# A change to a kernel

A Trainium2 kernel in raw Bass. Each change is traced through the code before it is run; then its result is given, and at the end why.

## The inputs

From the reference program:

~~~python
D_MODEL = 1024
BATCH = 1
SEQ = 256
DEPTH = 1
GRID_W = 64
CTX_LEN = 256
D_MIX = D_MODEL
CONV_CH = D_MIX // 2
CONV_WIDTH = 31
N_HEADS = 8
HEAD_DIM = (D_MIX - CONV_CH) // N_HEADS
ATTN_W = N_HEADS * HEAD_DIM
NA_ROWS = 8
NA_COLS = 16
QB_W = 16
KB_W = 32
N_EXPERTS = 16
D_EXPERT = 2048
EC_FACTOR = 2
N_MOD = 6
EPS = 1e-6
NEG_INF = -1e30
W_IN_COLS = 2 * CONV_CH + 3 * ATTN_W
DEPTH_2 = 2
CHUNK = 64
Q_BLOCK = 128
N_A_LAYERS = DEPTH_2 // 2
N_B_LAYERS = DEPTH_2 - N_A_LAYERS
NEG = -1e30
A_HEADS = 16
A_HEAD_DIM = D_MODEL // A_HEADS
IDX_HEADS = 8
IDX_DIM = 64
TOPK_MAX = 256
A_IN_COLS = A_HEADS * A_HEAD_DIM + 2 * A_HEAD_DIM + IDX_HEADS * IDX_DIM + IDX_DIM + IDX_HEADS
N_BUCKETS = 32
MAX_DISTANCE = 128
B_HEADS = 16
QK_NOPE = 64
QK_ROPE = 32
QK_DIM = QK_NOPE + QK_ROPE
V_DIM = 64
KV_LORA = 256
Q_LORA = 384
ROPE_THETA = 10000.0
D_FF = 4 * D_MODEL
_drawn_inputs = setup_inputs
def setup_inputs(seed=0):
    out = dict(first_inputs(seed))
    for name, value in second_inputs(seed + 1).items():
        if name != "x":
            out[name + "_2"] = value
    return out
def setup_inputs(seed=0):
    import zlib
    import numpy as np
    out = dict(_drawn_inputs(seed))
    spreads = {}
    factors = {'norm_mix_g': 3.491,
     'conv_b': 2.843,
     'conv_ln_g': 3.9,
     'conv_ln_b': 3.824,
     'rpb': 5.154,
     'norm_ffn_g': 2.805,
     'a_q_norm_2': 8.0,
     'a_k_norm_2': 8.0,
     'kv_norm_2': 8.0,
     'kv_lora_norm_2': 8.0,
     'k_norm_2': 8.0,
     'b_attn_norm_2': 8.0,
     'b_q_lora_norm_2': 8.0,
     'b_q_norm_2': 8.0}
    for name, (base, spread) in spreads.items():
        noise = np.random.default_rng([zlib.crc32(name.encode()), seed]).standard_normal(out[name].shape)
        drawn = base * np.exp(spread * noise) if base else spread * noise
        out[name] = jnp.asarray(drawn.astype(out[name].dtype))
    for name, factor in factors.items():
        out[name] = (out[name] * factor).astype(out[name].dtype)
    return out
~~~

## The kernel

This version passes the check below. Parts that the changes do not touch are left out, as marked.

~~~python
from contextlib import ExitStack
import numpy as np
import concourse.bass as bass
from concourse import mybir
F32 = mybir.dt.float32
F32R = mybir.dt.float32r
ALU = mybir.AluOpType
ACT = mybir.ActivationFunctionType
AX = mybir.AxisListType.X
P = 128
T = 256
NT = T // P
D = 1024
KD = D // P
EPS = 1e-6
NEG = -1e30
TAKEN = -3e38
GRID_W = 64
# ... lines 19 to 21 left out
NA_HEADS = 8
NA_ROWS, NA_COLS = 8, 16
HD = 64
# ... lines 25 to 30 left out
HEADS = 16
IDX_HEADS = 8
N_TOP = T // 4
A_COLS = 1736
A_K, A_V, A_QI, A_KI, A_WI = 1024, 1088, 1152, 1664, 1728
N_BUCKETS = 32
REL = 2 * T - 1
QK_NOPE, QK_ROPE, QK_DIM = 64, 32, 96
# ... lines 39 to 41 left out
SLOT = 4096
# ... lines 43 to 46 left out
C_ID, C_TRI, C_ONE, C_IOTA, C_COL, C_CHK, C_COS, C_SIN, C_REV, C_CHR, C_END = (
    0, 128, 256, 384, 416, 480, 608, 672, 736, 864, 992)
V_C, V_CC, V_MIX, V_FFN, V_A, V_KV, V_B, V_MLP = 0, 8, 16, 24, 32, 40, 48, 56
V_CB, V_LG, V_LB, V_KVL, V_QL, V_AQ, V_AK, V_KN, V_QN, V_END = 72, 76, 80, 84, 86, 89, 90, 91, 92, 93
# ... lines 51 to 59 left out
    first = np.clip(qc - NA_COLS // 2, 0, GRID_W - NA_COLS)
# ... lines 61 to 83 left out
        self.fills, self.signals, self.at, self.last, self.marks = [0] * 8, [0] * 8, {}, 7, {}
    def add(self, name, chunk=None, among=range(8)):
# ... lines 86 to 88 left out
        self.last = b
        self.signals[b] += chunk is None
        self.at[name] = (b, self.fills[b], self.signals[b], chunk)
        self.fills[b] += 1
    def mark(self, name):
        self.marks[name] = list(self.fills)
    def bank(self, name):
        return self.at[name][0]
    def filled(self, name):
        b, _, n, chunk = self.at[name]
        return (self.full[b], n) if chunk is None else (self.chunk_used, chunk + 1)
    def fill_sem(self, name):
        return self.full[self.at[name][0]]
    def drain_sem(self, name):
        return self.free[self.at[name][0]]
    def wait_free(self, eng, name):
        b, n, _, _ = self.at[name]
        if n:
            eng.wait_ge(self.free[b], n)
    def wait_all_free(self, eng, mark, among=range(8)):
        for b, n in enumerate(self.marks[mark]):
            if n and b in among:
                eng.wait_ge(self.free[b], n)
class Link:
    def __init__(self, eng, sem):
        self.eng, self.sem, self.n, self.turn = eng, sem, 0, 0
# ... lines 115 to 122 left out
def two_blocks(nc, I, out, rel_scratch):
    ctx = ExitStack()
    with ctx:
        def sb(name, shape, dtype=F32, scope=ctx):
            return scope.enter_context(nc.sbuf_tensor(name, shape, dtype))
        sems = {}
        def sem(name):
            if name not in sems:
                sems[name] = ctx.enter_context(nc.semaphore(name))
            return sems[name]
        REGIONS = {"ring": [SLOTS, SLOT], "xn": [NT, D], "feat": [4096], "big": [6144], "mid": [4096], "low": [4096],
# ... lines 134 to 136 left out
        ring_r, xn_r, feat_r, big_r, mid_r, low_r, prob_r = (sb(n + "_parts", [P] + w, F32R) for n, w in REGIONS.items())
# ... lines 138 to 140 left out
        vT = sb("vT", [P, V_END])
# ... lines 142 to 152 left out
        bank = [ctx.enter_context(nc.psum_tensor(f"bank{b}", [P, 512], F32)) for b in range(8)]
        def cut(region, at, *shape):
            n = int(np.prod(shape))
            v = region[:, at:at + n]
            if len(shape) == 2:
                v = v.rearrange("p (a b) -> p a b", a=shape[0])
            if len(shape) == 3:
                v = v.rearrange("p (a b c) -> p a b c", a=shape[0], b=shape[1])
            return v
# ... lines 162 to 165 left out
        ident, tri, ones, reverse, chkmask_r = (con[:, c:c + P] for c in (C_ID, C_TRI, C_ONE, C_REV, C_CHR))
        iota, colmask, chkmask = con[:, C_IOTA:C_IOTA + CAP], con[:, C_COL:C_COL + GRID_W], con[:, C_CHK:C_CHK + P]
        eps, warm = stat(1), stat(1)
# ... lines 169 to 174 left out
        bias = cut(big, 0, NT, NA_HEADS, T)
# ... lines 176 to 181 left out
        xnf = xn[:, :, :].rearrange("p t d -> p (t d)")
# ... lines 183 to 186 left out
        pexp = [browf[:, 512 * i:512 * i + 512] for i in range(3)]
        pT = [cut(prob, 512 * i, 4, P) for i in range(4)]
# ... lines 189 to 194 left out
        def parts(region, at, *shape):
            n = int(np.prod(shape))
            return tuple(cut(region, at + i * n, *shape) for i in range(2))
# ... lines 198 to 205 stand in the diff
        score, work = browf[:, 1024:1280], browf[:, 1280:1536]
        hkv, hb = parts(feat_r, 0, KD, T), parts(mid_r, 0, KD, T)
        ckr, dq = cut(xnf, 0, NT, KV_LORA + QK_ROPE), cut(xnf, 576, NT, Q_LORA)
        ckvT, dqT = parts(low_r, 0, 2, T), parts(low_r, 1024, 3, T)
        kv = cut(mid, 0, NT, HEADS, 2 * HD)
        K3, Q3 = cut(big, 0, NT, HEADS, QK_DIM), cut(big, 3072, NT, HEADS, QK_DIM)
# ... lines 212 to 217 stand in the diff
            return w[:, a:b].rearrange("(k p) n -> p k n", p=P)
        w_mod, w_in, w_out = I["w_mod"][0], I["w_in"][0], I["w_out"][0]
        chunks = []
        def chunk(src):
# ... lines 222 to 237 left out
        FIRST_SPLIT = len(chunks)
        A_CUTS = [(1024, 1536), (1536, A_COLS), (0, 512), (512, 1024)]
        pa_c = [chunk(cols(I["a_w_in_2"][0], a, b)) for a, b in A_CUTS]
        wo2 = [chunk(cols(I["a_w_o_2"][0], 512 * n, 512 * (n + 1))) for n in range(2)]
        first_mlp = [len(chunks)]
# ... lines 243 to 246 left out
        wo3 = [chunk(cols(I["b_w_o_2"][0], 512 * n, 512 * (n + 1))) for n in range(2)]
# ... lines 248 to 278 left out
        def split_no(n):
            return early_split.index(n) if n < FIRST_EXP else len(early_split) + n - FIRST_SPLIT
# ... lines 281 to 285 left out
        def loaded(n, width):
            return place(n)[:, 0:width]
        def high(n, width):
            return ring_r[:, high_slot(n), 0:width]
        def low_part(n, width):
            return big_r[:, 0:width] if n == proj["k"] else ring_r[:, slot(n), 0:width]
        def split_as(n, k, width):
            return tuple(v(n, k * width).rearrange("p (k n) -> p k n", k=k) for v in (high, low_part))
        def width_of(n):
            return SLOT if chunks[n] is None else chunks[n].shape[1] * chunks[n].shape[2]
        slot_full = [sem(f"slot_full{s}") for s in range(SLOTS + len(extra))]
        chunk_used = sem("chunk_used")
        banks = Banks([sem(f"bank_full{b}") for b in range(8)], [sem(f"bank_free{b}") for b in range(8)], chunk_used)
        def group(*names, chunk=None, among=range(8)):
            for i, name in enumerate(names):
                banks.add(name, chunk if i == len(names) - 1 else None, among)
# ... lines 302 to 315 left out
        N_AT = 16
        MODS_AT = (2, 5, 8, 11)
        def attention_groups(pre, n, among=range(8), beside={}):
# ... lines 319 to 341 left out
        group(*(f"x2T{i}" for i in range(4)), "lg", "ab2", "affT", "mkT", "pos", among=range(4))
        banks.mark("experts")
# ... lines 344 to 354 stand in the diff
        group(*(f"bT{i}" for i in range(4)), among=range(6))
        group("ckr0", "ckr1", chunk=dkv_c)
        group("dq0", "dq1", chunk=dq_c)
        group("ckvT")
        group(*(f"ukv{t}{n}" for t in range(NT) for n in range(4)), chunk=ukv_c)
        group("dqT0", "dqT1")
# ... lines 361 to 367 stand in the diff
        def index_group(g):
            if g < 2:
# ... lines 370 to 400 stand in the diff
        def bk(name):
            return bank[banks.bank(name)]
# ... lines 403 to 410 left out
        top8 = stat(8)
        aff, mk, posm = (stat(NT * N_EXP).rearrange("p (t e) -> p t e", t=NT) for _ in range(3))
        lg_m, lg_s, lg_r = stat(NT), stat(NT), stat(NT)
        hs = [stat(NT * HEADS) for _ in range(3)]
        wis = stat(NT * IDX_HEADS).rearrange("p (t h) -> p t h", t=NT)
        at_m, at_s, at_r = (stat(8).rearrange("p (b h) -> p b h", b=4) for _ in range(3))
# ... lines 417 to 467 left out
        def _(pool):
# ... lines 469 to 473 left out
            def weights_low(n):
                width = width_of(n)
                pool.wait_ge(sem("w_high"), split_no(n) + 1)
                pool.tensor_tensor(low_part(n, width), loaded(n, width), high(n, width).bitcast(F32), ALU.subtract)\
                    .then_inc(sem("w_low_in"), 1)
# ... lines 479 to 488 left out
                pool.wait_ge(sem("w_high" if half else "a_high"), 1)
# ... lines 490 to 499 left out
            pool.dma_start(gfin, gf.to_broadcast([P, D])).then_inc(sem("ld_gfin"), 16)
            pool.wait_ge(sem("xf"), NT)
# ... lines 502 to 516 stand in the diff
            def rows(v, src, r):
# ... lines 518 to 558 left out
            act.wait_ge(sem("eps"), 1)
# ... lines 560 to 563 left out
            def weights_high(n, b=0):
                width = width_of(n)
                full, count = loads(n)
                act.wait_ge(full, b * (16 * 6 // RAW) + count)
                if last_user(n, high_slot(n)):
                    act.wait_ge(chunk_used, b * 6 + last_user(n, high_slot(n)))
                act.activation(high(n, width), loaded(n, width), ACT.Copy).then_inc(sem("w_high"), 1)
# ... lines 571 to 583 left out
                    .then_inc(sem("w_high" if half else "a_high"), 1)
# ... lines 585 to 613 left out
            def attend(pre, step, out, signal, last_exp=None):
                def exp(i):
                    _, n, heads = step(i)
                    act.wait_ge(sem(pre + "_max"), i + 1)
                    for h in range(heads):
                        last = act.activation(pexp[i % 3][:, h * n:(h + 1) * n], bk(f"{pre}S{i}")[:, h * n:(h + 1) * n],
                                              ACT.Exp, bias=at_m[:, i % 4, h:h + 1], accum_out=at_s[:, i % 4, h:h + 1])
                    last.then_inc(banks.drain_sem(f"{pre}S{i}"), 1)
                def output(i):
                    dst, src = out(i)
                    act.wait_ge(*banks.filled(f"{pre}O{i}"))
                    act.activation(dst, src, ACT.Copy).then_inc(signal(i), 1)
                exp(0)
                for i in range(N_AT):
# ... lines 628 to 631 left out
                    _, n, heads = step(i)
                    n = heads * n // P
                    act.wait_ge(*banks.filled(f"{pre}T{i}"))
                    act.activation(pT[i % 4][:, 0:n, :], bk(f"{pre}T{i}")[:, 0:n * P].rearrange("p (a b) -> p a b", a=n),
                                   ACT.Copy).then_inc(banks.drain_sem(f"{pre}T{i}"), 1)
# ... lines 637 to 642 stand in the diff
                    .then_inc(sem("ln_sd"), 1)
            attend("na", local_step, na_out, lambda i: banks.drain_sem(f"naO{i}"), conv_deviation)
            for i in range(2):
                act.wait_ge(*banks.filled(f"yT{i}"))
                for m in (2 * i, 2 * i + 1):
                    last = act.activation(mixT[:, m, :], bk(f"yT{i}")[:, (m % 2) * T:(m % 2 + 1) * T], ACT.Silu,
                                          bias=vT[:, V_LB + m:V_LB + m + 1], scale=vT[:, V_LG + m:V_LG + m + 1])
# ... lines 650 to 709 left out
            def project_out(i):
                a, b = A_CUTS[i]
                act.wait_ge(*banks.filled(f"pa{i}1"))
                act.activation(pa[:, 1, a:b], bk(f"pa{i}1")[:, 0:b - a], ACT.Copy).then_inc(banks.drain_sem(f"pa{i}1"), 1)
            def head_rms(name, n, scale, count):
# ... lines 715 to 738 stand in the diff
            mlp_units(0)
# ... lines 740 to 789 left out
            def heads_out(name, dst, v, pairs):
                for i in pairs:
                    act.wait_ge(*banks.filled(f"{name}{i}"))
                    act.activation(dst[0:QK_DIM, 2 * i:2 * i + 2, :],
                                   bk(f"{name}{i}")[0:QK_DIM, :].rearrange("p (a b) -> p a b", a=2), ACT.Copy,
# ... lines 795 to 802 stand in the diff
            mlp_units(1)
        @block.tensor
        def _(pe):
            def need(n, turn=0):
                full, count = loads(n)
# ... lines 808 to 810 left out
            def end(ins, name):
                ins.then_inc(chunk_used if banks.at[name][3] is not None else banks.fill_sem(name), 1)
# ... lines 813 to 824 left out
            def token_major(name, hT, w, n0, width):
# ... lines 826 to 829 left out
                end(last, name)
# ... lines 831 to 838 stand in the diff
                return pe.matmul(out, a[0], b[0], start=False, stop=stop, skip_group_check=True)
# ... lines 840 to 924 left out
            def attend(pre, step, scores, outputs, between=None):
                def score_group(i):
                    banks.wait_free(pe, f"{pre}S{i}")
                    _, n, heads = step(i)
                    for h in range(heads):
                        q, k = scores(i, h)
                        last = pe.matmul(bk(f"{pre}S{i}")[:, h * n:(h + 1) * n], q, k, start=True, stop=True)
                    end(last, f"{pre}S{i}")
                score_group(0)
                score_group(1)
                for i in range(N_AT + 1):
# ... lines 936 to 944 left out
                    if i:
                        pe.wait_ge(*drained(f"{pre}T{i - 1}"))
                        banks.wait_free(pe, f"{pre}O{i - 1}")
# ... lines 948 to 953 stand in the diff
# ... lines 954 to 1082 left out
            with pe.Fori(1, N_EXP) as e:
# ... lines 1084 to 1096 stand in the diff
            turn_tokens(pa[:, :, A_QI:A_KI], "qiT", 2, reverse)
            banks.wait_free(pe, "wi")
# ... lines 1099 to 1102 left out
            pe.wait_ge(sem("dup"), 1)
# ... lines 1104 to 1110 left out
            for g in range(6):
                t, n, heads = index_group(g)
                banks.wait_free(pe, f"ix{g}")
                for j, h in enumerate(heads):
                    p0 = HD * (h % 2)
# ... lines 1116 to 1127 stand in the diff
                    pe.wait_ge(sem("q_normed"), i // 2 + 1)
                banks.wait_free(pe, f"q2T{i}")
                for k in (2 * i, 2 * i + 1):
                    for t in range(NT):
                        c = (k % 2) * T + t * P
# ... lines 1133 to 1153 stand in the diff
                    n = mlp_chunk(layer, c, False)
# ... lines 1155 to 1221 left out
            for name, src, ready in (("k3T", K3, "k3"), ("q3T", Q3, "q3")):
                for i in range(8):
                    pe.wait_ge(sem(ready), 1 + (name == "q3T" and i >= 4))
                    banks.wait_free(pe, f"{name}{i}")
                    for j in range(2):
                        for t in range(NT):
# ... lines 1228 to 1249 stand in the diff
            mlp(1)
        @block.vector
        def _(dve):
            link = Link(dve, sem("dve_order"))
            def split(ap, a):
                return ap.rearrange("p (a b) -> p a b", a=a)
            def normed(name, dst, src, width, t):
                _, rs, rr = norms[name]
# ... lines 1258 to 1278 left out
            def weights_low(n, turn=0, part=0, of=1):
                width = width_of(n)
                cs = slice(width * part // of, width * (part + 1) // of)
                if part == 0:
                    dve.wait_ge(sem("w_high"), split_no(n) + 1 + turn)
                last = dve.tensor_tensor(low_part(n, width)[:, cs], loaded(n, width)[:, cs], high(n, width)[:, cs].bitcast(F32),
                                         ALU.subtract)
                if part == of - 1:
                    last.then_inc(sem("w_low"), 1)
            dve.memset(eps, EPS).then_inc(sem("eps"), 1)
# ... lines 1289 to 1291 left out
            dve.tensor_copy(vT[:, 0:V_MIX], bk("cvec")[:, 0:V_MIX]).then_inc(banks.drain_sem("cvec"), 1)
# ... lines 1293 to 1298 stand in the diff
            for t in range(NT):
                normed("rx", xn, x, D, t).then_inc(sem("rx_xn"), 1)
# ... lines 1301 to 1402 left out
            def attend(pre, step, add_biases, out=None, between=None):
                def maxima(i):
                    _, n, heads = step(i)
                    s = split(bk(f"{pre}S{i}")[:, 0:heads * n], heads)
                    dve.wait_ge(*banks.filled(f"{pre}S{i}"))
                    add_biases(i, s)
                    dve.tensor_reduce(at_m[:, i % 4, 0:heads], s, AX, ALU.max, negate=True).then_inc(sem(pre + "_max"), 1)
# ... lines 1410 to 1419 left out
                    dve.wait_ge(sem(pre + "_hi"), i + 1)
# ... lines 1421 to 1430 left out
                        between(i)
# ... lines 1432 to 1437 stand in the diff
                if i == TURN1 + 1:
# ... lines 1439 to 1487 left out
            for v in range(2):
                dve.tensor_copy(AB2[:, v, :].rearrange("p (i k) -> p k i", k=2),
                                bk("ab2")[:, 8 * v:8 * v + 8].rearrange("p (k i) -> p k i", k=2))\
# ... lines 1491 to 1499 stand in the diff
            dve.wait_ge(*banks.filled("affT"))
# ... lines 1501 to 1558 left out
            def project_out(i):
                a, b = A_CUTS[i]
                dve.wait_ge(*banks.filled(f"pa{i}0"))
# ... lines 1562 to 1583 stand in the diff
            last.then_inc(sem("dup"), 1)
            plain("qiT", qiT, 2)
            dve.wait_ge(*banks.filled("wi"))
            dve.tensor_scalar(wis, split(bk("wi")[:, 0:NT * IDX_HEADS], NT), IDX_HEADS ** -0.5, None, ALU.mult)\
                .then_inc(banks.drain_sem("wi"), 1)
            dve.wait_ge(*drained("wi"))
# ... lines 1590 to 1633 stand in the diff
                        dve.wait_ge(*banks.filled(f"{name}{t}{n}"))
# ... lines 1635 to 1754 left out
            for part in range(2):
# ... lines 1756 to 1769 left out
                def heads(v, n):
# ... lines 1771 to 1774 left out
                dve.tensor_tensor(qr, qr, rot, ALU.add).then_inc(sem("q3"), 1)
            for i in range(4, 8):
                dve.wait_ge(*banks.filled(f"q3T{i}"))
# ... lines 1778 to 1789 stand in the diff
        "w_out", "norm_ffn_g", "w_router", "w_gate", "w_up", "w_down", "norm_final_g", "rel_bias_2", "a_attn_norm_2",
# ... lines 1791 to 1811 left out
~~~

## The check

Each version is built for the chip and then run in the instruction-level simulator with its race detector on. The run must end, and the outputs must be finite and agree with the reference within bounds. A version can fail by a data race, a semaphore race, a deadlock, NaN or inf, wrong values, a read of memory that it has not written, or a refusal by the build. The simulator fills memory that was never written with NaN and refuses most reads of bytes that still belong to an earlier tile.

## Change 1, to the kernel above

~~~diff
--- before.py
+++ after.py
@@ -198,8 +198,9 @@
         hA2 = parts(feat_r, 0, KD, T)
         hx = [parts(feat_r, 0, KD, T), (cut(low_r, 0, KD, T), cut(mid_r, 2048, KD, T))]
         strips = cut(big, 0, HEADS, 384)
-        bias0 = cut(xnf, 0, HEADS, P)
-        pa, selm = cut(mid, 0, NT, A_COLS), cut(mid, 3472, NT, T)
+        ident_r = xn_r[:, 0, 0:P]
+        squares = cut(prob, 0, 2, NT, 512)
+        pa, selm, selm_r = cut(mid, 0, NT, A_COLS), cut(mid, 3472, NT, T), cut(mid_r, 3472, NT, T)
         qT2, qiT, kT2, kiT = cut(low, 0, KD, T), cut(low, 2048, 4, T), low[:, 3072:3328], low[:, 3328:3584]
         kdup, kidup = cut(low, 3584, NT, P), cut(low, 3840, NT, P)
         rel2 = [browf[:, 512 * i:512 * (i + 1)] for i in range(2)]
@@ -212,6 +213,7 @@
         q_squares, k_squares = cut(browf, 0, NT, HEADS // 2, QK_DIM), cut(prob, 0, NT * HEADS, QK_NOPE)
         kT3, qT3 = cut(low, 0, HEADS, T), cut(feat, 0, HEADS, T)
         boT = parts(big_r, 0, KD, T)
+        bo = cut(xnf, 0, NT, D)
         uT = [parts(prob_r, 0, 4, T), parts(big_r, 4096, 4, T), parts(xn_r[:, :, :].rearrange("p t d -> p (t d)"), 0, 4, T)]
         relu_sb = [browf[:, 512 * i:512 * (i + 1)] for i in range(2)]
         def cols(w, a, b):
@@ -344,11 +346,28 @@
         group(*(f"hT{i}" for i in range(4)), among=range(6))
         for i in range(2):
             group(f"pa{i}0", f"pa{i}1", chunk=pa_c[i])
-        group("qiT0", "qiT1", "wi", "kkT", "ix0", "ix1", "ix2", "ix3", "ix4", "ix5")
-        for i in range(2, 4):
-            group(f"pa{i}0", f"pa{i}1", chunk=pa_c[i])
-        group(*(f"q2T{i}" for i in range(4)))
-        attention_groups("sa", N_AT)
+        banks.mark("score")
+        SCORE = bank[7]
+        unscored = range(7)
+        group("pa20", among=unscored)
+        held_back = banks.bank("pa20")
+        group("qiT0", "qiT1", "wi", "kkT", "ix0", "ix1", "ix2", "ix3", "ix4", "ix5",
+              among=[b for b in unscored if b != held_back])
+        group("pa21", chunk=pa_c[2], among=unscored)
+        group("pa30", "pa31", chunk=pa_c[3], among=unscored)
+        group(*(f"q2T{i}" for i in range(4)), among=unscored)
+        def pair_groups(pre):
+            group(f"{pre}S0", f"{pre}S1")
+            for i in range(N_AT + 2):
+                if i + 2 < N_AT:
+                    group(f"{pre}S{i + 2}")
+                if i < N_AT:
+                    group(f"{pre}T{i}")
+                if 0 < i <= N_AT:
+                    group(f"{pre}O{i - 1}")
+                if i >= 3 and i % 2:
+                    group(f"{pre}X{(i - 3) // 2}")
+        pair_groups("sa")
         out_groups("ao", wo2)
         group(*(f"m0T{i}" for i in range(4)))
         banks.mark("mlp0")
@@ -361,7 +380,7 @@
         for n in range(2):
             group(*(f"uq{t}{2 * n + m}" for t in range(NT) for m in range(2)), chunk=uq_c[n])
         group(*(f"k3T{i}" for i in range(8)), *(f"q3T{i}" for i in range(8)))
-        attention_groups("la", N_AT)
+        pair_groups("la")
         out_groups("bo", wo3)
         group(*(f"m1T{i}" for i in range(4)))
         banks.mark("mlp1")
@@ -370,31 +389,26 @@
                 return 0, P, range(g, IDX_HEADS, 2)
             first = 4 * ((g - 2) // 2) + g % 2
             return 1, T, (first, first + 2)
-        def sparse_heads(i):
+        def pair_heads(i):
             first = 4 * (i % 8 // 2) + i % 2
             return slice(first, first + 3, 2)
+        def head_at(i, h):
+            return pair_heads(i).start + 2 * h
+        def pair_rows(j):
+            return slice(2 * (j % 4), 2 * (j % 4) + 2), slice(P * (j // 4), P * (j // 4 + 1))
         in_parts = [f"{g}{i}" for g, n in (("hT", 4), ("m0T", 4), ("bT", 4), ("bTq", 4)) for i in range(n)]
         in_parts += ["ckvT", "dqT0", "dqT1"] + [f"m1T{i}" for i in range(4)]
+        pool_split = [pa_c[3]] + wo2 + first_mlp[0:1] + wo3 + first_mlp[1:2]
         def hi_out(name):
             return sem("hi_out"), in_parts.index(name) + 1
         def local_step(i):
             return i // 8, 2 * T, 1
         def tile_step(i):
             return i // 8, P * (i // 8 + 1), 2
-        def pair_step(i):
-            return i % 2, P * (i % 2 + 1), 2
         def na_out(i):
             t, h = i // 8, i % 8
             p0 = HD * (h % 2)
             return (mixT[p0:p0 + HD, 4 + h // 2, t * P:(t + 1) * P][:, ::-1], bk(f"naO{i}")[p0:p0 + HD, 0:P])
-        def sa_out(i, part):
-            t, first = i // 8, sparse_heads(i).start
-            p0 = HD * (first % 2)
-            return (hA2[part][p0:p0 + HD, first // 2:first // 2 + 2, t * P:(t + 1) * P][:, :, ::-1],
-                    bk(f"saO{i}")[p0:p0 + HD, 0:T].rearrange("p (a b) -> p a b", a=2))
-        def la_out(i, part):
-            t = i % 2
-            return boT[part][:, i // 2, t * P:(t + 1) * P], bk(f"laO{i}")[:, 0:P]
         def drained(name):
             b, n, _, _ = banks.at[name]
             return banks.free[b], n + 1
@@ -502,15 +516,33 @@
             pool.wait_ge(sem("rel_saved"), 16)
             pool.dma_start(strips, bass.AP(rel_scratch.tensor, 0, [[1, P], [REL, HEADS], [1, 384]]))\
                 .then_inc(sem("ld_strips"), 16)
-            pool.wait_ge(sem("ld_strips"), 16)
-            for t in range(NT):
-                n = P * (t + 1)
-                pool.wait_ge(sem("selected"), t + 1)
-                b = strips[:, :, 0:n] if t else bias0
-                pool.tensor_tensor(b, strips[:, :, P * (1 - t):P * (1 - t) + n],
-                                   selm[:, t, 0:n].unsqueeze(1).to_broadcast([P, HEADS, n]), ALU.add).then_inc(sem("sa_bias"), 1)
-                if t == 0:
-                    pool.wait_ge(sem("sa_bias"), 1)
+            def split_low(n):
+                width = width_of(n) // 4
+                pool.wait_ge(sem("w_high"), split_no(n) + 1)
+                for part in range(4):
+                    cs = slice(width * part, width * (part + 1))
+                    last = pool.tensor_tensor(low_part(n, 4 * width)[:, cs], loaded(n, 4 * width)[:, cs],
+                                              high(n, 4 * width)[:, cs].bitcast(F32), ALU.subtract)
+                last.then_inc(sem("w_low_pool"), 1)
+            def heads_scaled(i):
+                at, n = A_CUTS[i][0], NT * HEADS // 2
+                pool.wait_ge(sem("q_scale"), i - 1)
+                for t in range(NT):
+                    h3 = pa[:, t, at:at + 512].rearrange("p (h d) -> p h d", d=HD)
+                    r = hs[2][:, n * (i - 2) + t * 8:n * (i - 2) + (t + 1) * 8]
+                    last = pool.tensor_tensor(h3, h3, r.unsqueeze(2).to_broadcast([P, 8, HD]), ALU.mult)
+                last.then_inc(sem("q_normed"), 1)
+            pool.wait_ge(sem("dup"), 1)
+            split_low(pa_c[3])
+            heads_scaled(2)
+            heads_scaled(3)
+            split_low(wo2[0])
+            split_low(wo2[1])
+            split_low(first_mlp[0])
+            pool.wait_ge(sem("q3"), 2)
+            split_low(wo3[0])
+            split_low(wo3[1])
+            split_low(first_mlp[1])
         @block.scalar
         def _(act):
             link = Link(act, sem("act_order"))
@@ -637,6 +669,41 @@
                     if i:
                         output(i - 1)
                 output(N_AT - 1)
+            def attend_pairs(pre, token_out, parts_out):
+                def exp(i):
+                    _, n, heads = tile_step(i)
+                    act.wait_ge(sem(pre + "_max"), i + 1)
+                    for h in range(heads):
+                        last = act.activation(pexp[i % 3][:, h * n:(h + 1) * n], bk(f"{pre}S{i}")[:, h * n:(h + 1) * n],
+                                              ACT.Exp, bias=at_m[:, i % 4, h:h + 1], accum_out=at_s[:, i % 4, h:h + 1])
+                    last.then_inc(banks.drain_sem(f"{pre}S{i}"), 1)
+                def output(i):
+                    act.wait_ge(*banks.filled(f"{pre}O{i}"))
+                    act.wait_ge(sem(pre + "_scale"), i + 1)
+                    for h in range(2):
+                        c = HD * head_at(i, h)
+                        last = act.activation(token_out[:, i // 8, c:c + HD], bk(f"{pre}O{i}")[:, HD * h:HD * (h + 1)], ACT.Copy,
+                                              scale=at_r[:, i % 4, h:h + 1])
+                    last.then_inc(banks.drain_sem(f"{pre}O{i}"), 1)
+                def high_out(j):
+                    rows, tokens = pair_rows(j)
+                    act.wait_ge(*banks.filled(f"{pre}X{j}"))
+                    act.activation(parts_out[0][:, rows, tokens],
+                                   bk(f"{pre}X{j}")[:, 0:T].rearrange("p (a b) -> p a b", a=2), ACT.Copy).then_inc(sem(pre + "_hi"), 1)
+                exp(0)
+                for i in range(N_AT):
+                    if i + 1 < N_AT:
+                        exp(i + 1)
+                    n = tile_step(i)[1] * 2 // P
+                    act.wait_ge(*banks.filled(f"{pre}T{i}"))
+                    act.activation(pT[i % 4][:, 0:n, :], bk(f"{pre}T{i}")[:, 0:n * P].rearrange("p (a b) -> p a b", a=n),
+                                   ACT.Copy).then_inc(banks.drain_sem(f"{pre}T{i}"), 1)
+                    if i:
+                        output(i - 1)
+                    if i >= 3 and i % 2:
+                        high_out((i - 3) // 2)
+                output(N_AT - 1)
+                high_out(7)
             def conv_deviation():
                 act.wait_ge(sem("ln_var"), 1)
                 act.activation(ln_sd, ln_mv.rearrange("p (t a) -> p t a", t=2)[:, :, 1], ACT.Sqrt, bias=eps)\
@@ -715,24 +782,42 @@
                 act.wait_ge(sem(name + "_ss"), count)
                 act.activation(hs[1][:, 0:n], hs[0][:, 0:n], ACT.Sqrt, bias=eps, scale=scale)\
                     .then_inc(sem(name + "_root"), 1)
+            def query_squares(i):
+                at = A_CUTS[i][0]
+                for t in range(NT):
+                    act.wait_ge(*banks.filled(f"pa{i}{t}"))
+                    act.activation(pa[:, t, at:at + 512], bk(f"pa{i}{t}")[:, :], ACT.Copy)
+                    act.activation(squares[:, i - 2, t, :], bk(f"pa{i}{t}")[:, :], ACT.Square)\
+                        .then_inc(banks.drain_sem(f"pa{i}{t}"), 1)
+            def query_root(i):
+                act.wait_ge(sem("q_ss"), i - 1)
+                n = NT * HEADS // 2
+                cs = slice(n * (i - 2), n * (i - 1))
+                act.activation(hs[1][:, cs], hs[0][:, cs], ACT.Sqrt, bias=eps, scale=1.0 / HD).then_inc(sem("q_root"), 1)
             project_out(0)
             project_out(1)
             head_rms("qk", NT, 1.0 / HD, 1)
+            act.activation(ident_r, ident, ACT.Copy).then_inc(sem("ident_r"), 1)
             weights_high(pa_c[3])
             for g in range(6):
+                if g == 4:
+                    query_squares(2)
                 act.wait_ge(*banks.filled(f"ix{g}"))
                 if g >= 2:
                     act.wait_ge(sem("ix_used"), g - 1)
                 act.activation(rel2[g % 2], bk(f"ix{g}")[:, :], ACT.Relu, scale=HD ** -0.5)\
                     .then_inc(banks.drain_sem(f"ix{g}"), 1)
-            for i in (2, 3):
-                if i == 2:
-                    weights_high(wo2[0])
-                project_out(i)
-                head_rms("qk", 16, 1.0 / HD, i)
+            query_root(2)
+            query_squares(3)
+            weights_high(wo2[0])
+            query_root(3)
             weights_high(wo2[1])
+            for i in range(4):
+                act.wait_ge(*banks.filled(f"q2T{i}"))
+                act.activation(qT2[:, 2 * i:2 * i + 2, :], bk(f"q2T{i}")[:, :].rearrange("p (a b) -> p a b", a=2), ACT.Copy,
+                               scale=vT[:, V_AQ:V_AQ + 1]).then_inc(banks.drain_sem(f"q2T{i}"), 1)
+            attend_pairs("sa", pa, hA2)
             weights_high(first_mlp[0])
-            attend("sa", tile_step, lambda i: sa_out(i, 0), lambda i: sem("sa_hi"))
             warm_root()
             rms("rm0", x, xn, D, residual_done("ao"))
             parts_high("m0T", hA2, v=V_MLP)
@@ -795,8 +880,8 @@
                                    scale=vT[0:QK_DIM, v:v + 1]).then_inc(banks.drain_sem(f"{name}{i}"), 1)
             heads_out("k3T", kT3, V_KN, range(8))
             heads_out("q3T", qT3, V_QN, range(4))
+            attend_pairs("la", bo, boT)
             weights_high(first_mlp[1])
-            attend("la", pair_step, lambda i: la_out(i, 0), lambda i: sem("la_hi"))
             warm_root()
             rms("rm1", x, xn, D, residual_done("bo"))
             parts_high("m1T", hA2, v=V_MLP + KD)
@@ -831,8 +916,10 @@
             def need_split(n, turn=0):
                 if n < FIRST_EXP:
                     pe.wait_ge(sem("w_low_in"), split_no(n) + 1)
+                elif n in pool_split:
+                    pe.wait_ge(sem("w_low_pool"), pool_split.index(n) + 1)
                 else:
-                    pe.wait_ge(sem("w_low"), n - FIRST_SPLIT + 1 + turn)
+                    pe.wait_ge(sem("w_low"), n - FIRST_SPLIT + 1 + turn - sum(m < n for m in pool_split))
             def split_product(out, a, b, start, stop):
                 pe.matmul(out, a[1], b[0], start=start, stop=False, skip_group_check=True)
                 pe.matmul(out, a[0], b[1], start=False, stop=False, skip_group_check=True)
@@ -948,6 +1035,42 @@
                         end(outputs(i - 1), f"{pre}O{i - 1}")
                     if between:
                         between(i)
+            def attend_pairs(pre, scores, outputs, token_out, order):
+                def score_group(i):
+                    banks.wait_free(pe, f"{pre}S{i}")
+                    scores(i)
+                def turn_out(j):
+                    rows, tokens = pair_rows(j)
+                    t = j // 4
+                    pe.wait_ge(*drained(f"{pre}O{8 * t + rows.stop - 1}"))
+                    banks.wait_free(pe, f"{pre}X{j}")
+                    for a in range(2):
+                        k = rows.start + a
+                        last = pe.transpose(bk(f"{pre}X{j}")[:, a * P:(a + 1) * P], token_out[:, t, k * P:(k + 1) * P], order)
+                    end(last, f"{pre}X{j}")
+                score_group(0)
+                score_group(1)
+                for i in range(N_AT + 2):
+                    if i + 2 < N_AT:
+                        score_group(i + 2)
+                    if i < N_AT:
+                        n = tile_step(i)[1]
+                        pe.wait_ge(*drained(f"{pre}S{i}"))
+                        banks.wait_free(pe, f"{pre}T{i}")
+                        for b in range(2 * n // P):
+                            last = pe.transpose(bk(f"{pre}T{i}")[:, b * P:(b + 1) * P], pexp[i % 3][:, b * P:(b + 1) * P], ident)
+                        end(last, f"{pre}T{i}")
+                    if 0 < i <= N_AT:
+                        pe.wait_ge(*drained(f"{pre}T{i - 1}"))
+                        banks.wait_free(pe, f"{pre}O{i - 1}")
+                        nb = tile_step(i - 1)[0] + 1
+                        for h in range(2):
+                            for b in range(nb):
+                                last = pe.matmul(bk(f"{pre}O{i - 1}")[:, HD * h:HD * (h + 1)], pT[(i - 1) % 4][:, h * nb + b, :],
+                                                 outputs(i - 1, h, b), start=(b == 0), stop=(b == nb - 1))
+                        end(last, f"{pre}O{i - 1}")
+                    if i >= 3 and i % 2:
+                        turn_out((i - 3) // 2)
             def na_scores(i, _):
                 h, p0 = i % 8, HD * (i % 2)
                 return qT1[p0:p0 + HD, h // 2, (i // 8) * P:(i // 8 + 1) * P], kT1[p0:p0 + HD, h // 2, :]
@@ -1084,13 +1207,14 @@
                 expert(e, FIRST_EXP + PER_EXP, (e - 1) * (16 * PER_EXP // SLOTS))
             turn_tokens(xn, "hT", ready="ra_xn")
             pe.wait_ge(*drained("hT3"))
-            def project(i):
+            def project(i, tiles=range(NT)):
                 a, b = A_CUTS[i]
                 need_split(pa_c[i])
-                for t in range(NT):
+                for t in tiles:
                     token_major_split(f"pa{i}{t}", hA2, split_as(pa_c[i], KD, b - a), t * P, b - a)
             project(0)
             project(1)
+            project(2, [0])
             for i in range(2):
                 for t in range(NT):
                     pe.wait_ge(*drained(f"pa{i}{t}"))
@@ -1116,12 +1240,20 @@
                     last = pe.matmul(bk(f"ix{g}")[:, j * n:(j + 1) * n], qiT[p0:p0 + HD, h // 2, t * P:(t + 1) * P],
                                      kiT[p0:p0 + HD, 0:n], start=True, stop=True)
                 end(last, f"ix{g}")
-            def sa_scores(i, h):
-                t, n = i // 8, P * (i // 8 + 1)
-                head = sparse_heads(i).start + 2 * h
-                p0 = HD * (head % 2)
-                return qT2[p0:p0 + HD, head // 2, t * P:(t + 1) * P], kT2[p0:p0 + HD, 0:n]
-            project(2)
+            def sa_scores(i):
+                t, n, _ = tile_step(i)
+                s = bk(f"saS{i}")
+                for h in range(2):
+                    hh = head_at(i, h)
+                    p0 = HD * (hh % 2)
+                    pe.matmul(s[:, h * n:(h + 1) * n], qT2[p0:p0 + HD, hh // 2, t * P:(t + 1) * P], kT2[p0:p0 + HD, 0:n],
+                              start=True, stop=False, skip_group_check=True)
+                if i % 8 == 0:
+                    pe.wait_ge(sem("selected"), t + 1)
+                end(pe.matmul(s[:, 0:2 * n].rearrange("p (a b) -> p a b", a=2), ident_r,
+                              selm_r[:, t, 0:n].unsqueeze(1).to_broadcast([P, 2, n]),
+                              start=False, stop=True, skip_group_check=True), f"saS{i}")
+            project(2, [1])
             project(3)
             for i in range(4):
                 if i % 2 == 0:
@@ -1133,21 +1265,18 @@
                         last = pe.transpose(bk(f"q2T{i}")[:, c:c + P], pa[:, t, k * P:(k + 1) * P], reverse)
                 end(last, f"q2T{i}")
             pe.wait_ge(*drained("q2T3"))
-            def sa_outputs(i):
-                nb = i // 8 + 1
-                for b in range(nb):
-                    last = pe.matmul(sa_out(i, 0)[1], pa[:, b, A_V:A_V + HD], pT[i % 4][:, b:b + nb + 1:nb, :],
-                                     start=(b == 0), stop=(b == nb - 1))
-                return last
-            attend("sa", tile_step, sa_scores, sa_outputs)
-            for i in range(N_AT):
-                pe.wait_ge(*drained(f"saO{i}"))
-            def out_product(names, cs, hT):
-                for t in range(NT):
+            pe.wait_ge(sem("ident_r"), 1)
+            def sa_values(i, h, b):
+                return pa[:, b, A_V:A_V + HD]
+            attend_pairs("sa", sa_scores, sa_values, pa, reverse)
+            def out_product(names, cs, hT, pre):
+                for t in range(NT):
+                    for j in range(4 * t, 4 * t + 4):
+                        pe.wait_ge(*drained(f"{pre}X{j}"))
                     for n, c in enumerate(cs):
                         need_split(c)
                         token_major_split(f"{names}{t}{n}", hT, split_as(c, KD, 512), t * P, 512)
-            out_product("ao", wo2, hA2)
+            out_product("ao", wo2, hA2, "sa")
             def mlp(layer):
                 n0 = 2 * N_FC * layer
                 def up(c, turn=0, turn_n=0):
@@ -1228,22 +1357,19 @@
                             c = j * T + t * P
                             last = pe.transpose(bk(f"{name}{i}")[0:QK_DIM, c:c + P], src[:, t, 2 * i + j, :], ident)
                     end(last, f"{name}{i}")
-            def la_scores(i, h):
-                t, n, hh = i % 2, P * (i % 2 + 1), 2 * (i // 2) + h
-                return qT3[0:QK_DIM, hh, t * P:(t + 1) * P], kT3[0:QK_DIM, hh, 0:n]
-            def la_outputs(i):
-                nb = i % 2 + 1
-                for b in range(nb):
-                    for h in range(2):
-                        last = pe.matmul(bk(f"laO{i}")[HD * h:HD * h + HD, 0:P], kv[:, b, 2 * (i // 2) + h, HD:],
-                                         pT[i % 4][:, h * nb + b, :], start=(b == 0), stop=(b == nb - 1))
-                return last
+            def la_scores(i):
+                t, n, _ = tile_step(i)
+                for h in range(2):
+                    hh = head_at(i, h)
+                    last = pe.matmul(bk(f"laS{i}")[:, h * n:(h + 1) * n], qT3[0:QK_DIM, hh, t * P:(t + 1) * P],
+                                     kT3[0:QK_DIM, hh, 0:n], start=True, stop=True)
+                end(last, f"laS{i}")
+            def la_values(i, h, b):
+                return kv[:, b, head_at(i, h), HD:]
             pe.wait_ge(*drained("k3T7"))
             pe.wait_ge(*drained("q3T7"))
-            attend("la", pair_step, la_scores, la_outputs)
-            for i in range(N_AT):
-                pe.wait_ge(*drained(f"laO{i}"))
-            out_product("bo", wo3, boT)
+            attend_pairs("la", la_scores, la_values, bo, ident)
+            out_product("bo", wo3, boT, "la")
             turn_tokens(xn, "m1T", ready="rm1_xn")
             pe.wait_ge(*drained("m1T3"))
             banks.wait_all_free(pe, "mlp1")
@@ -1293,6 +1419,7 @@
             dve.wait_ge(*banks.filled("vT"))
             dve.tensor_copy(vT[:, V_MIX:], bk("vT")[:, V_MIX:V_END]).then_inc(banks.drain_sem("vT"), 1)
             dve.wait_ge(*drained("vT"))
+            dve.tensor_scalar(vT[:, V_AQ:V_AQ + 1], vT[:, V_AQ:V_AQ + 1], HD ** -0.5, None, ALU.mult)
             link(dve.memset(vT[QK_NOPE:QK_DIM, V_KN:V_QN + 1], 1.0))
             dve.tensor_scalar(vT[0:QK_DIM, V_QN:V_QN + 1], vT[0:QK_DIM, V_QN:V_QN + 1], QK_DIM ** -0.5, None, ALU.mult)\
                 .then_inc(sem("qk_gain"), 1)
@@ -1432,6 +1559,31 @@
                 if out:
                     low_outputs(N_AT - 2)
                     low_outputs(N_AT - 1)
+            def attend_pairs(pre, add_biases, parts_out):
+                def maxima(i):
+                    _, n, _ = tile_step(i)
+                    s = split(bk(f"{pre}S{i}")[:, 0:2 * n], 2)
+                    dve.wait_ge(*banks.filled(f"{pre}S{i}"))
+                    add_biases(i, s)
+                    dve.tensor_reduce(at_m[:, i % 4, :], s, AX, ALU.max, negate=True).then_inc(sem(pre + "_max"), 1)
+                def output_scale(i):
+                    dve.wait_ge(*drained(f"{pre}S{i}"))
+                    dve.reciprocal(at_r[:, i % 4, :], at_s[:, i % 4, :]).then_inc(sem(pre + "_scale"), 1)
+                def low_out(j):
+                    rows, tokens = pair_rows(j)
+                    dve.wait_ge(sem(pre + "_hi"), j + 1)
+                    dve.tensor_tensor(parts_out[1][:, rows, tokens], split(bk(f"{pre}X{j}")[:, 0:T], 2),
+                                      parts_out[0][:, rows, tokens].bitcast(F32), ALU.subtract)\
+                        .then_inc(banks.drain_sem(f"{pre}X{j}"), 1)
+                maxima(0)
+                for i in range(N_AT):
+                    if i + 1 < N_AT:
+                        maxima(i + 1)
+                    output_scale(i)
+                    if i >= 4 and i % 2 == 0:
+                        low_out((i - 4) // 2)
+                low_out(6)
+                low_out(7)
             def na_bias(i, s):
                 link(dve.tensor_tensor(s[:, 0, 0:T], s[:, 0, 0:T], bias[:, i // 8, i % 8, :], ALU.add))
             def na_between(i):
@@ -1491,9 +1643,11 @@
                     .then_inc(*((sem("ab2"), 1) if v == 0 else (banks.drain_sem("ab2"), 1)))
             dve.wait_ge(sem("ab2"), 1)
             dve.wait_ge(*drained("ab2"))
-            def take_largest(values, rest, m8, n):
+            def take_largest(values, rest, m8, n, halfway=None):
                 src = values
-                for _ in range(n // 8):
+                for r in range(n // 8):
+                    if r == n // 16 and halfway:
+                        halfway()
                     link(dve.max(m8, src))
                     link(dve.match_replace(rest, m8, src, TAKEN))
                     src = rest
@@ -1562,22 +1716,26 @@
                 dve.tensor_copy(pa[:, 0, a:b], bk(f"pa{i}0")[:, 0:b - a]).then_inc(banks.drain_sem(f"pa{i}0"), 1)
                 for t in range(NT):
                     dve.wait_ge(*drained(f"pa{i}{t}"))
-            def head_norm(at, heads, count):
-                n = NT * heads
-                view = pa[:, :, at:at + heads * HD]
-                squares = prob[:, 0:n * HD]
-                link(dve.tensor_tensor(split(squares, NT), view, view, ALU.mult))
-                dve.tensor_reduce(hs[0][:, 0:n], split(squares, n), AX, ALU.add).then_inc(sem("qk_ss"), 1)
-                dve.wait_ge(sem("qk_root"), count)
-                link(dve.reciprocal(hs[2][:, 0:n], hs[1][:, 0:n]))
-                for t in range(NT):
-                    h3 = split(view[:, t, :], heads)
-                    last = dve.tensor_tensor(h3, h3, hs[2][:, t * heads:(t + 1) * heads].unsqueeze(2)
-                                             .to_broadcast([P, heads, HD]), ALU.mult)
-                return last
+            def key_norm():
+                view = pa[:, :, A_K:A_K + HD]
+                k2 = prob[:, 0:NT * HD]
+                link(dve.tensor_tensor(split(k2, NT), view, view, ALU.mult))
+                dve.tensor_reduce(hs[0][:, 0:NT], split(k2, NT), AX, ALU.add).then_inc(sem("qk_ss"), 1)
+                dve.wait_ge(sem("qk_root"), 1)
+                link(dve.reciprocal(hs[2][:, 0:NT], hs[1][:, 0:NT]))
+                return dve.tensor_tensor(view, view, hs[2][:, 0:NT].unsqueeze(2).to_broadcast([P, NT, HD]), ALU.mult)
+            def query_scale(i):
+                n = NT * HEADS // 2
+                cs = slice(n * (i - 2), n * (i - 1))
+                for t in range(NT):
+                    dve.wait_ge(*drained(f"pa{i}{t}"))
+                dve.tensor_reduce(hs[0][:, cs], squares[:, i - 2, :, :].rearrange("p t (h d) -> p (t h) d", d=HD), AX, ALU.add)\
+                    .then_inc(sem("q_ss"), 1)
+                dve.wait_ge(sem("q_root"), i - 1)
+                dve.reciprocal(hs[2][:, cs], hs[1][:, cs]).then_inc(sem("q_scale"), 1)
             project_out(0)
             project_out(1)
-            link(head_norm(A_K, 1, 1))
+            link(key_norm())
             for half in range(2):
                 dve.tensor_copy(kdup[:, :, HD * half:HD * half + HD], pa[:, :, A_K:A_K + HD])
                 last = dve.tensor_copy(kidup[:, :, HD * half:HD * half + HD], pa[:, :, A_KI:A_KI + HD])
@@ -1590,44 +1748,34 @@
             dve.wait_ge(*banks.filled("kkT"))
             dve.tensor_scalar(kT2, bk("kkT")[:, 0:T], vT[:, V_AK:V_AK + 1], None, ALU.mult)
             dve.tensor_copy(kiT, bk("kkT")[:, T:2 * T]).then_inc(banks.drain_sem("kkT"), 1)
+            banks.wait_all_free(dve, "score", [7])
             for g in range(6):
                 t, n, heads = index_group(g)
                 dve.wait_ge(*drained(f"ix{g}"))
                 for j, h in enumerate(heads):
-                    r, w, s = rel2[g % 2][:, j * n:(j + 1) * n], wis[:, t, h:h + 1], score[:, 0:n]
+                    r, w, s = rel2[g % 2][:, j * n:(j + 1) * n], wis[:, t, h:h + 1], SCORE[:, 0:n]
                     if h == 0:
                         last = dve.tensor_scalar(s, r, w, None, ALU.mult)
                     else:
-                        last = dve.scalar_tensor_tensor(out=s, in0=r, scalar=w, in1=s, op0=ALU.mult, op1=ALU.add)
+                        last = dve.scalar_tensor_tensor(out=score[:, 0:n] if h == IDX_HEADS - 1 else s, in0=r, scalar=w, in1=s,
+                                                        op0=ALU.mult, op1=ALU.add)
                     if j < len(heads) - 1:
                         link(last)
                 last.then_inc(sem("ix_used"), 1)
                 dve.wait_ge(sem("ix_used"), g + 1)
                 if g in (1, 5):
                     link(dve.tensor_tensor(score[:, n - P:n], score[:, n - P:n], chkmask_r, ALU.add))
-                    take_largest(score[:, 0:n], work[:, 0:n], top8, N_TOP)
+                    take_largest(score[:, 0:n], work[:, 0:n], top8, N_TOP, t == 1 and (lambda: query_scale(3)))
                     link(dve.tensor_tensor(selm[:, t, 0:n], work[:, 0:n], score[:, 0:n], ALU.not_equal))
-                    dve.tensor_scalar(selm[:, t, 0:n], selm[:, t, 0:n], -1.0, -NEG, ALU.add, ALU.mult)\
+                    dve.tensor_scalar(selm_r[:, t, 0:n], selm[:, t, 0:n], -1.0, -NEG, ALU.add, ALU.mult)\
                         .then_inc(sem("selected"), 1)
-                if g == 1:
-                    weights_low(pa_c[3])
-            for i in (2, 3):
-                project_out(i)
-                head_norm(A_CUTS[i][0], 8, i).then_inc(sem("q_normed"), 1)
-                dve.wait_ge(sem("q_normed"), i - 1)
-            for i in range(4):
-                dve.wait_ge(*banks.filled(f"q2T{i}"))
-                dve.tensor_scalar(qT2[:, 2 * i:2 * i + 2, :], split(bk(f"q2T{i}")[:, :], 2), vT[:, V_AQ:V_AQ + 1], HD ** -0.5,
-                                  ALU.mult, ALU.mult).then_inc(banks.drain_sem(f"q2T{i}"), 1)
+                if g == 3:
+                    query_scale(2)
+            dve.wait_ge(sem("ld_strips"), 16)
             def sa_bias(i, s):
                 t, n, _ = tile_step(i)
-                dve.wait_ge(sem("sa_bias"), t + 1)
-                b = strips[:, sparse_heads(i), 0:n] if t else bias0[:, sparse_heads(i), :]
-                link(dve.tensor_tensor(s, s, b, ALU.add))
-            def sa_between(i):
-                if i < 12:
-                    weights_low((wo2[0], wo2[1], first_mlp[0])[i // 4], part=i % 4, of=4)
-            attend("sa", tile_step, sa_bias, sa_out, sa_between)
+                link(dve.tensor_tensor(s, s, strips[:, pair_heads(i), P * (1 - t):P * (1 - t) + n], ALU.add))
+            attend_pairs("sa", sa_bias, hA2)
             def residual(name, norm):
                 for t in range(NT):
                     for n in range(2):
@@ -1778,12 +1926,9 @@
                 dve.tensor_scalar(qT3[0:QK_DIM, 2 * i:2 * i + 2, :], split(bk(f"q3T{i}")[0:QK_DIM, :], 2), vT[0:QK_DIM, V_QN:V_QN + 1],
                                   None, ALU.mult).then_inc(banks.drain_sem(f"q3T{i}"), 1)
             def la_mask(i, s):
-                n = s.shape[2]
+                n = tile_step(i)[1]
                 link(dve.tensor_tensor(s[:, :, n - P:n], s[:, :, n - P:n], chkmask.unsqueeze(1).to_broadcast([P, 2, P]), ALU.add))
-            def la_between(i):
-                if i < 12:
-                    weights_low((wo3[0], wo3[1], first_mlp[1])[i // 4], part=i % 4, of=4)
-            attend("la", pair_step, la_mask, la_out, la_between)
+            attend_pairs("la", la_mask, boT)
             residual("bo", "rm1")
             mlp(1, "x_out")
 _INS = ["x", "c", "ctx", "c_ctx", "w_mod", "b_mod", "norm_mix_g", "w_in", "conv_w", "conv_b", "conv_ln_g", "conv_ln_b", "rpb",
~~~

### Trace

1. The diff, hunk by hunk.
- Views: `bias0` goes. `ident_r` is xn_r[:, 0, 0:128], `squares` is prob 0..2047, `selm_r` is an F32R view of `selm`, and `bo` is a view of xn.
- Banks: mark "score", `SCORE = bank[7]`, groups among 0..6 with pa20 held back, `pair_groups` for "sa" and "la".
- Helpers: `pair_heads`, `head_at`, `pair_rows`, `pool_split`; `sa_out` and `la_out` go.
- Pool: mask adds go; `split_low` (w_low_pool) and `heads_scaled` (q_normed) come.
- ACT: `attend_pairs`, `query_squares`, `query_root`, the ident_r copy, q2T evacuation.
- PE: `need_split` branch, `attend_pairs`, project(2) split by tile, the mask added by matmul in `sa_scores`, X waits in `out_product`.
- DVE: V_AQ prescaled, `attend_pairs`, `halfway`, `key_norm`, `query_scale`, score accumulation in PSUM, `sa_bias` from strips, `la_mask`.

2. ident_r. ACT writes it after `project_out(0)`; PE reached pa00 only after `drained("hT3")`, so the transposes of xn are complete. PE reads it after `pe.wait_ge(sem("ident_r"), 1)`. Closed by those two waits.

3. Bank 7. Does PE reuse it while DVE accumulates? `banks.wait_all_free(dve, "score", [7])` covers earlier fills, and later groups stay in 0..6 until saS0. PE starts "sa" after `drained("q2T3")`; q2T2 needs q_normed 2, which needs q_scale 2, from `query_scale(3)` called halfway through `take_largest` at t = 1. By then g = 5 has passed `ix_used` 6, and h = 7 wrote `score` in SBUF. That chain orders bank 7.

4. The index loop. Heads: g 0 is 0,2,4,6; g 1 is 1,3,5,7; g 2..5 are (0,2), (1,3), (4,6), (5,7). Head 0 starts the sum and head 7 ends it in both tiles. The `scalar_tensor_tensor` has one PSUM tensor input, SCORE, which VectorE may take.

5. Deadlock at g = 4? ACT waits there for pa21, which PE fills after ix5. ix4 and ix5 need older groups free, drained by DVE or ACT without ix4; the choosing lines of `add` are left out, but a rotation over six banks gives wi and kkT. DVE after g = 3 waits for pa20 and pa21 drained, then for q_root 1. By then ix_used is 4, so ACT can finish ix4 (needs 3) and ix5 (needs 4) and reach `query_root(2)` with q_ss 1. No cycle.

6. q_scale and squares. hs slices are 0:16 and 16:32; `(t h)` gives t*8+h, matching Pool's `r`. `k2` in prob was reduced before qk_ss, which ACT waited for, so `squares` may overwrite it. pT reuses prob after ACT waited for q_ss 2.

7. pexp[2] overlays `score` and `work`. exp(2) waits for sa_max 3, issued by DVE after the whole index loop. Ordered.

8. `sa_scores(0)`, t = 0, n = 128, bank s. For h = 0, head 0: matmul into s[:, 0:128], `start=True, stop=False`. For h = 1, head 2: matmul into s[:, 128:256], again `start=True, stop=False`. Then the mask: `ident_r` against selm_r into s[:, 0:256], `start=False, stop=True`. Does the second start leave the first half's written bits set? The Trainium skill's page on PSUM says that the first matmul of a group clears the bits over the whole 2 KiB bank on the quadrants it writes, and that a later matmul without the flag overwrites where the bit is clear.

9. Running the bits by hand. After h = 0: columns 0..127 set. After h = 1: the bank is cleared, then 128..255 set. Mask matmul: columns 128..255 add; columns 0..127 find the bit clear and overwrite. Head 0's scores are replaced by the mask alone, 0 or -1e30. All outputs cover 128 partitions, so no quadrant escapes. `skip_group_check=True` is on all three, so no group check speaks for them.

10. Middle and last trips. At i = 8, n = 256: h = 0 in columns 0..255, h = 1 in 256..511, one bank of 512 fp32, so the same clearing. At i = 15, `head_at` gives 13 and 15; head 13 loses its scores. The first head of each pair is 0,1,4,5,8,9,12,13: eight of sixteen heads, on both tiles.

11. What do those heads compute? DVE adds `strips`, then max, exp and values. Softmax runs over mask plus relative bias, with q·k missing. Everything is finite: selected keys hold 0 plus bias. The q and k norms are scaled by 8 each, so q·k matters much. Could the omission be harmless? No later line adds the product back.

12. Attention rings. at_s[i%4] is rewritten by exp(i+4), which needs maxima(i+4), after output_scale(i) on DVE. at_r is rewritten by output_scale(i+4), after exp(i+4), which ACT issues after output(i). turn_out(0) waits for O1, whose pairs 0 and 1 hold heads 0..3, the two 128-column blocks it transposes. X is drained by `low_out`, after sa_hi j+1. At the end, low_out(6) and low_out(7) match high_out(6) and high_out(7). No fault shows.

13. "la" scores have start and stop both true and nothing accumulates after, so the same clearing harms nothing there. The O groups run head by head, each finishing its b loop before the next start, so that too is sound.

14. Pool splits. `pool_split` order pa_c[3], wo2, mlp0, wo3, mlp1 matches Pool's calls; each waits for w_high. need_split subtracts the Pool entries below n. wo2[1]'s high part comes before attention, first_mlp[0]'s after, so no wait is circular.

15. Weighing. No race, cycle or unwritten read was found in the printed lines. The lost scores of step 9 follow on every schedule, since PE issues the three matmuls in order into one bank. The expected failure is finite but wrong values.

Verdict before the run: it gives wrong values (chance of passing: 5 in 100).

### Result

The version failed with a data race.

~~~text
RaceCondition: Single-core race (core 0)
READ(feat) without proper synchronization with prior op WRITE(feat) which is Activation instruction #405, but this READ is only synchronized with Activation instructions through #404.
Prior Instruction I-1295 : ACT Activation wait:S[bank_full4]>=27 out=[dt.float32@feat_set+512:[[4096, 96], [1, 512]]] in=[dt.float32@bank4_set:[[512, 96], [1, 512]], 0, dt.float32@vT_set+92:[[93, 96], [1, 1]], 0] func=ActivationFunctionType.Copy  update:S[bank_free4]++1
Current Instruction I-4920 :  PE Matmult out=[dt.float32@bank3_set+128:[[512, 128], [1, 128]]] in=[dt.float32@low_set+512:[[4096, 96], [1, 128]], dt.float32@feat_set+512:[[4096, 96], [1, 128]]] start_tensor_calc=True stop_tensor_calc=True tile_size=(128, 128) tile_position=(0, 0)  update:S[bank_full3]++1
~~~

## Trying a fix

PE's read of `feat` from column 512 is head 2 of `qT3`: the second matmul of `la_scores(0)`, since `head_at(0, 1)` is 2. ACT #405 wrote it, evacuating `q3T1` from bank 4. PE waits for `k3T7`, which precedes it on ACT, and `q3T7`, which DVE drains. `wait_free` for `laS0` on bank 3 adds likely `q3T0`, #404. The old pairs 0,1 needed no more; the new call `attend_pairs("la", la_scores, ...)` pairs 0 with 2, and head 6 in trip 2 likewise needs `q3T3`. A wait for `q3T3`, ACT's last, covers all four; draining each trip's pair would take more waits. Separately, step 9's lost scores remain: `sa_scores` needs one start covering both heads. Putting the mask first supplies it.

~~~diff
--- before.py
+++ after.py
@@ -1244,14 +1244,15 @@
                 t, n, _ = tile_step(i)
                 s = bk(f"saS{i}")
+                if i % 8 == 0:
+                    pe.wait_ge(sem("selected"), t + 1)
+                pe.matmul(s[:, 0:2 * n].rearrange("p (a b) -> p a b", a=2), ident_r,
+                          selm_r[:, t, 0:n].unsqueeze(1).to_broadcast([P, 2, n]),
+                          start=True, stop=False, skip_group_check=True)
                 for h in range(2):
                     hh = head_at(i, h)
                     p0 = HD * (hh % 2)
-                    pe.matmul(s[:, h * n:(h + 1) * n], qT2[p0:p0 + HD, hh // 2, t * P:(t + 1) * P], kT2[p0:p0 + HD, 0:n],
-                              start=True, stop=False, skip_group_check=True)
-                if i % 8 == 0:
-                    pe.wait_ge(sem("selected"), t + 1)
-                end(pe.matmul(s[:, 0:2 * n].rearrange("p (a b) -> p a b", a=2), ident_r,
-                              selm_r[:, t, 0:n].unsqueeze(1).to_broadcast([P, 2, n]),
-                              start=False, stop=True, skip_group_check=True), f"saS{i}")
+                    last = pe.matmul(s[:, h * n:(h + 1) * n], qT2[p0:p0 + HD, hh // 2, t * P:(t + 1) * P], kT2[p0:p0 + HD, 0:n],
+                                     start=False, stop=True, skip_group_check=True)
+                end(last, f"saS{i}")
             project(2, [1])
             project(3)
@@ -1368,4 +1369,5 @@
                 return kv[:, b, head_at(i, h), HD:]
             pe.wait_ge(*drained("k3T7"))
+            pe.wait_ge(*drained("q3T3"))
             pe.wait_ge(*drained("q3T7"))
             attend_pairs("la", la_scores, la_values, bo, ident)
~~~

The `q3T3` wait orders all four ACT writes of `qT3` before any "la" score, and ACT reaches it without "la", so no cycle arises. In `sa_scores` the mask matmul clears the bank once and sets the bits of all 2n columns; each head then adds to its own half. Zero plus the product keeps the selected scores. The `selected` wait comes slightly earlier but depends on nothing in "sa". A later race hidden by the first is the main risk. Chance of passing: 80 in 100.

The patched version passed the check.

The run confirms that the race is gone and the outputs agree; no run tested either hunk alone, so the lost scores were never shown as wrong values, and the patched version was not run on a chip. The patch cures both faults. Moving the `selected` waits gives up no overlap: `drained("q2T3")` rests on `query_scale(3)`, which DVE calls after `selected` 1, and before `saS8` PE has waited for exponentials whose maxima DVE issues after `selected` 2. "`sa_scores` needs one start covering both heads" is too strong: a start on head 0's product alone clears the bank.

## Why change 1 failed

The race detector asks for a wait that covers the very write being read. The Trainium skill's overview agrees: engines run independently unless a semaphore orders them, so DVE's drain of a later group says nothing of ACT's `q3T1` write, for which DVE had not waited. Before the change, `2 * (i // 2) + h` kept steps 0 and 1 within one group, and bank waits likely covered later heads. A chip could read stale queries too; not run. For the scores, step 8's rule decides.

The trace in hindsight. No step visited the "la" entry. Step 13 looked at "la" only for start flags, and step 1 listed `pair_heads` without following head numbers back to `q3T` groups. It was left unchecked that `pe.wait_ge(*drained("q3T7"))` covers every writer of `qT3`. Printed code showed otherwise: `heads_out` takes `range(4)` on ACT, and DVE takes `for i in range(4, 8)`.

Steps 8 to 10 stand by the PSUM page.

Step 15 was false in "No race", and wrong in ranking: values are compared at the end, while the race detector stops a run midway.

To carry over. When a change reorders which heads an attention step reads, map each first operand back to the group and engine that writes it; a wait on the last group covers only that group, earlier compute on the engine that drained it, and what that engine had itself waited for. A bank-reuse wait covers the same for the group that held the bank before.
